# A change to a kernel

A Trainium2 kernel in raw Bass. Each change is traced through the code before it is run; then its result is given, and at the end why.

## The inputs

From the reference program:

~~~python
D_MODEL = 1024
BATCH = 1
SEQ = 512
DEPTH = 2
HEAD_DIM = 64
A_HEADS = 8
A_WIDTH = A_HEADS * HEAD_DIM
DILATED_PATTERNS = ((128, 1), (512, 4), (2048, 16))
DIL_BLOCK = 128
DIFF_HEADS = 4
DIFF_QK_WIDTH = 2 * DIFF_HEADS * HEAD_DIM
DIFF_V_DIM = 2 * HEAD_DIM
DIFF_V_WIDTH = DIFF_HEADS * DIFF_V_DIM
Q_BLOCK = 128
ATT_IN_WIDTH = 3 * A_WIDTH + 2 * DIFF_QK_WIDTH + DIFF_V_WIDTH
ATT_MIX_WIDTH = A_WIDTH + DIFF_V_WIDTH
ROPE_THETA = 10000.0
HGRN_EXPAND = 128
HGRN_HEADS = D_MODEL // HGRN_EXPAND
HGRN_KEY_DIM = HGRN_EXPAND
HGRN_VAL_DIM = D_MODEL // HGRN_HEADS
HGRN_FORGET_WIDTH = HGRN_HEADS * HGRN_KEY_DIM
HGRN_VAL_WIDTH = HGRN_HEADS * HGRN_VAL_DIM
REC_IN_WIDTH = 2 * HGRN_FORGET_WIDTH + 2 * HGRN_VAL_WIDTH
REC_MIX_WIDTH = HGRN_VAL_WIDTH
HGRN_CHUNK = 64
FFN_HIDDEN = (8 * D_MODEL + 3 * 256 - 1) // (3 * 256) * 256
N_ATT_LAYERS = (DEPTH + 1) // 2
N_REC_LAYERS = DEPTH // 2
NORM_EPS = 1e-6
NEG_INF = -1e30
_drawn_inputs = setup_inputs
def setup_inputs(seed: int = 0) -> dict:
    key = jax.random.key(seed)
    ks = jax.random.split(key, 12)
    def dense(k, shape, fan_in):
        return jax.random.normal(k, shape, jnp.float32) * fan_in ** -0.5
    x = jax.random.normal(ks[0], (BATCH, SEQ, D_MODEL), jnp.float32)
    norm_gains = 1.0 + 0.05 * jax.random.normal(ks[1], (DEPTH, 4, D_MODEL), jnp.float32)
    att_w_in = dense(ks[2], (N_ATT_LAYERS, D_MODEL, ATT_IN_WIDTH), D_MODEL)
    att_lambda = 0.1 * jax.random.normal(ks[3], (N_ATT_LAYERS, 4, HEAD_DIM), jnp.float32)
    att_subln = 1.0 + 0.05 * jax.random.normal(ks[4], (N_ATT_LAYERS, DIFF_V_DIM), jnp.float32)
    att_w_out = dense(ks[5], (N_ATT_LAYERS, ATT_MIX_WIDTH, D_MODEL), ATT_MIX_WIDTH)
    rec_w_in = dense(ks[6], (N_REC_LAYERS, D_MODEL, REC_IN_WIDTH), D_MODEL)
    rec_lower_bounds = 0.5 * jax.random.normal(ks[7], (N_REC_LAYERS, HGRN_FORGET_WIDTH), jnp.float32)
    rec_gnorm = 1.0 + 0.05 * jax.random.normal(ks[8], (N_REC_LAYERS, HGRN_VAL_DIM), jnp.float32)
    rec_w_out = dense(ks[9], (N_REC_LAYERS, REC_MIX_WIDTH, D_MODEL), REC_MIX_WIDTH)
    ffn_w_in = dense(ks[10], (DEPTH, D_MODEL, 2 * FFN_HIDDEN), D_MODEL)
    ffn_w_out = dense(ks[11], (DEPTH, FFN_HIDDEN, D_MODEL), FFN_HIDDEN)
    return {'x': x, 'norm_gains': norm_gains, 'att_w_in': att_w_in, 'att_lambda': att_lambda,
            'att_subln': att_subln, 'att_w_out': att_w_out, 'rec_w_in': rec_w_in,
            'rec_lower_bounds': rec_lower_bounds, 'rec_gnorm': rec_gnorm, 'rec_w_out': rec_w_out,
            'ffn_w_in': ffn_w_in, 'ffn_w_out': ffn_w_out}
def setup_inputs(seed=0):
    import zlib
    import numpy as np
    out = dict(_drawn_inputs(seed))
    spreads = {}
    factors = {'att_lambda': 6.858}
    for name, (base, spread) in spreads.items():
        noise = np.random.default_rng([zlib.crc32(name.encode()), seed]).standard_normal(out[name].shape)
        drawn = base * np.exp(spread * noise) if base else spread * noise
        out[name] = jnp.asarray(drawn.astype(out[name].dtype))
    for name, factor in factors.items():
        out[name] = (out[name] * factor).astype(out[name].dtype)
    return out
~~~

## The kernel

This version passes the check below. Parts that the changes do not touch are left out, as marked.

~~~python
from contextlib import ExitStack
import numpy as np
import concourse.bass as bass
from concourse import mybir
P = 128
F32 = mybir.dt.float32
F32R = mybir.dt.float32r
U8 = mybir.dt.uint8
ALU = mybir.AluOpType
ACT = mybir.ActivationFunctionType
AXX = mybir.AxisListType.X
D = 1024
T = 512
KT = D // P
TT = T // P
HD = 64
SCALE = HD ** -0.5
FFN = 2816
FT = FFN // P
UC = 256
# ... lines 21 to 27 left out
ATT_IN = 0
ATT_OUT = ATT_IN + 12
FFN_IN = (ATT_OUT + 4, ATT_OUT + 4 + 22 + 12 + 16 + 4)
FFN_OUT = (FFN_IN[0] + 22, FFN_IN[1] + 22)
REC_IN = FFN_OUT[0] + 12
# ... lines 33 to 37 left out
        self.sem, self.names, self.k = sem, names, 0
        self.at = {n: k + 1 for k, n in enumerate(names)}
        assert len(self.at) == len(names)
    def wait(self, eng, name, i=0):
        eng.wait_ge(self.sem, i * len(self.names) + self.at[name])
    def done(self, ins, name):
        assert self.names[self.k % len(self.names)] == name, (name, self.names[self.k % len(self.names)])
        self.k += 1
        ins.then_inc(self.sem, 1)
def trunk(nc, x, norm_gains, att_w_in, att_lambda, att_subln, att_w_out, rec_w_in,
          rec_lower_bounds, rec_gnorm, rec_w_out, ffn_w_in, ffn_w_out,
          cos_t, sin_t, mask_a, mask_b, ident_in, level_masks, out):
    with ExitStack() as ctx:
        def sb(name, shape, dt=F32):
            return ctx.enter_context(nc.sbuf_tensor(name, shape, dt))
        def sem(name):
            return ctx.enter_context(nc.semaphore(name))
# ... lines 55 to 57 left out
        bank = [ctx.enter_context(nc.psum_tensor(f"bank{i}", [P, T], F32)) for i in range(8)]
        xres = sb("xres", [P, KT, T])
        act_hi = sb("act_hi", [P, KT, T], F32R)
        (act_lo,) = phase(("act_lo", [P, KT, T], F32R))
# ... lines 62 to 65 left out
        ident = sb("ident", [P, P])
        ones = sb("ones", [P, P])
        eps_col = sb("eps_col", [P, 1])
        one_col = sb("one_col", [P, 1])
        pad = sb("pad", [P, 8])
        cols = sb("cols", [P, C_ALL])
        rB = sb("rB", [P, T])
        rM = sb("rM", [P, T])
        rT = sb("rT", [P, TT])
        ln_tmp = sb("ln_tmp", [P, T])
        lnT_tmp = sb("lnT_tmp", [P, TT])
        sq_ring = sb("sq_ring", [P, 2, T])
        xsq = sb("xsq", [P, T])
# ... lines 79 to 89 stand in the diff
             ("rinv", [P, 4, 4], F32), ("osq", [P, T], F32), ("oss", [P, 3, TT], F32),
             ("lam_in", [P, 4, HD], F32), ("lam_s", [P, 8], F32), ("colsrc", [P, P], F32))
        x_in = x_in[:, 0:1].rearrange("p a b c d t -> p (a b c d t)").rearrange("p (a b) -> p a b", a=TT)
        (mix_att,) = phase(("mix_att", [P, KT, T], F32))
        hid_hi, hid_lo, f_g, f_u = phase(
            ("hid_hi", [P, FT, T], F32R), ("hid_lo", [P, FT, T], F32R),
            ("f_g", [P, 2, T], F32), ("f_u", [P, T], F32))
# ... lines 97 to 114 left out
        unit_done = sem("unit_done")
        x_in_sem = [sem(f"x_in{t}") for t in range(TT)]
        rmask_ready = sem("rmask_ready")
        ident_in_sem, small_in, rope_in, masks_in, rmask_in = (
            sem("ident_in"), sem("small_in"), sem("rope_in"), sem("masks_in"), sem("rmask_in"))
        setup = sem("setup")
        colsT, colsR = sem("colsT"), sem("colsR")
        lam_v, lam_a, lam_t = sem("lam_v"), sem("lam_a"), sem("lam_t")
        xT_done = sem("xT_done")
        x_new = sem("x_new")
        x_hi, x_lo = sem("x_hi"), sem("x_lo")
        x_sq, x_acc = sem("x_sq"), sem("x_acc")
        stat_mm, stat_ln, r_ready = sem("stat_mm"), sem("stat_ln"), sem("r_ready")
        m_evac, m_acc = sem("m_evac"), sem("m_acc")
        m_mm, m_ln, rM_ready, m_scaled = sem("m_mm"), sem("m_ln"), sem("rM_ready"), sem("m_scaled")
# ... lines 130 to 135 stand in the diff
        pT_act, pT_dve, pv_done, rinv_done, o_done = (
            sem("pT_act"), sem("pT_dve"), sem("pv_done"), sem("rinv_done"), sem("o_done"))
        oT_done, oa_hi, oa_lo = sem("oT_done"), sem("oa_hi"), sem("oa_lo")
        bw_done, bn_a, bn_v = sem("bw_done"), sem("bn_a"), sem("bn_v")
        yT_done, y_copied, y_out_sem = sem("yT_done"), sem("y_copied"), sem("y_out_sem")
        ffn_v = [sem("ffn_v0"), sem("ffn_v1")]
        ffn_a = [sem("ffn_a0"), sem("ffn_a1")]
        lb_v, lb_a = sem("lb_v"), sem("lb_a")
        rv_evac = sem("rv_evac")
        s_qf = sem("qf_evac")
        hg_v, hg_a, hg_p = sem("hg_v"), sem("hg_a"), sem("hg_p")
# ... lines 147 to 150 left out
        fview = lambda ap: ap.bitcast(F32)
# ... lines 152 to 165 left out
        def split_hi(act, pair, slot, halves=False):
            if isinstance(pair, int) and pair * 2 + slot >= UNITS:
                return
            if not (isinstance(pair, int) and pair == 0):
                act.wait_ge(unit_done, pair * 2 + (slot - 1))
            act.wait_ge(raw_in[slot], pair * 16 + 16)
            nc.scalar.activation(of_unit(whi, slot, halves), of_unit(raw, slot, halves), ACT.Copy).then_inc(w_hi, 1)
        def split_lo(dve, pair, slot, halves=False):
            if isinstance(pair, int) and pair * 2 + slot >= UNITS:
                return
            dve.wait_ge(w_hi, pair * 2 + slot + 1)
            nc.vector.tensor_tensor(of_unit(wlo, slot, halves), of_unit(raw, slot, halves),
                                    fview(of_unit(whi, slot, halves)), ALU.subtract).then_inc(w_lo, 1)
        def unit_features(pe, pair, slot, nk, hi, lo, banks, k0=0, first=True, last=True,
                          rope_cols=False, ready=None, free=None):
            pe.wait_ge(w_lo, pair * 2 + slot + 1)
            if free is not None:
                pe.wait_ge(*free)
            for k in range(nk):
                if ready is not None:
                    pe.wait_ge(ready[0], ready[1] + k0 + k + 1)
                for m in range(2):
                    if rope_cols:
                        pick = lambda w: w[:, slot].rearrange("p k n -> p (k n)")[:, (m * KT + k) * P:(m * KT + k + 1) * P]
                    else:
                        pick = lambda w: w[:, slot, k, m * P:(m + 1) * P]
                    o = bank[banks + m][:, :]
                    nc.tensor.matmul(o, pick(whi), hi[:, k0 + k, :], start=first and k == 0, stop=False)
                    nc.tensor.matmul(o, pick(whi), lo[:, k0 + k, :], start=False, stop=False)
                    mm = nc.tensor.matmul(o, pick(wlo), hi[:, k0 + k, :], start=False,
                                          stop=last and k == nk - 1)
            mm.then_inc(unit_done, 1)
        def unit_tokens(pe, pair, slot, banks, ready=None, free=None):
            pe.wait_ge(w_lo, pair * 2 + slot + 1)
            if free is not None:
                pe.wait_ge(*free)
            for k in range(KT):
                if ready is not None:
                    pe.wait_ge(ready[0], ready[1] + k + 1)
                for t in range(TT):
                    o = bank[banks + t // 2][:, (t % 2) * UC:(t % 2 + 1) * UC]
                    a_hi, a_lo = (a[:, k, t * P:(t + 1) * P] for a in (act_hi, act_lo))
                    nc.tensor.matmul(o, a_hi, whi[:, slot, k, :], start=k == 0 and t % 2 == 0,
                                     stop=False, skip_group_check=True)
                    nc.tensor.matmul(o, a_lo, whi[:, slot, k, :], start=False, stop=False,
                                     skip_group_check=True)
                    mm = nc.tensor.matmul(o, a_hi, wlo[:, slot, k, :], start=False,
                                          stop=k == KT - 1, skip_group_check=True)
            mm.then_inc(unit_done, 1)
# ... lines 215 to 278 left out
        def post_dve(dve, b, mix):
            dve.wait_ge(rM_ready, b)
            for c in range(KT + 2):
                if c < KT:
                    nc.vector.scalar_tensor_tensor(out=mix[:, c, :], in0=mix[:, c, :], scalar=gain(2 * b - 1, c),
                                                   in1=rM[:, :], op0=ALU.mult, op1=ALU.mult).then_inc(m_scaled, 1)
                if 1 <= c <= KT:
                    dve.wait_ge(m_scaled, KT * (b - 1) + c)
                    nc.vector.tensor_tensor(xres[:, c - 1, :], xres[:, c - 1, :], mix[:, c - 1, :],
                                            ALU.add).then_inc(x_new, 1)
                if c >= 2 and b < 4:
                    tile_lo(dve, b, c - 2)
        block = ctx.enter_context(nc.Block())
        @block.sync
        def _(sp):
# ... lines 294 to 321 stand in the diff
                w1, w2 = ffn_w_in[layer], ffn_w_out[layer]
                with sp.Fori(0, FFN // UC) as i:
                    load(sp, i + FFN_IN[layer] // 2, 0, weight_rows(w1, 0, KT, i * UC))
                    load(sp, i + FFN_IN[layer] // 2, 1, weight_rows(w1, 0, KT, i * UC + FFN))
                with sp.Fori(0, 2) as i:
# ... lines 327 to 363 left out
        qf = REC_IN // 2 + 2
        bw = Steps(bw_done, ["rinv", "lrinv", "scaled", "w"])
        bn = Steps(bn_v, ["ss", "o"])
        bna = Steps(bn_a, ["sq", "ln", "r"])
        FV = ["g0", "g1", "u0", "h0", "u1", "h1", "lo0", "lo1"]
# ... lines 369 to 380 stand in the diff
            tr = nc.tensor.transpose
            pe.wait_ge(ident_in_sem, 16)
            pe.wait_ge(small_in, 16 * 5)
            tr(bank[7][:, 0:C_ALL], colsrc[0:C_ALL, :], ident[0:C_ALL, 0:C_ALL]).then_inc(colsT, 1)
            for c in range(KT):
                if c >= 4:
                    pe.wait_ge(x_new, c - 3)
                for t in range(TT):
                    if c == 0:
                        pe.wait_ge(x_in_sem[t], 16)
                    last = tr(bank[c % 4][:, t * P:(t + 1) * P], x_in[:, t, c * P:(c + 1) * P], ident[:, :])
                last.then_inc(xT_done, 1)
            pe.wait_ge(setup, 1)
            pe.wait_ge(lam_v, 3)
            mm(bank[6][:, 0:1], ones[0:1, :], lam_s[0:1, 4:5], start=True, stop=True).then_inc(lam_t, 1)
            def qk_pair(p):
                for s in range(2):
                    first = isinstance(p, int) and p == 0
                    unit_features(pe, p, s, KT, act_hi, act_lo, 2 * s, rope_cols=True,
                                  ready=(x_lo, 0) if first and s == 0 else None,
                                  free=(x_new, 8) if first else (rope_mul, p * 2 + (s - 1)))
                    if first and s == 0:
                        stat_pe(pe, 0)
# ... lines 404 to 492 stand in the diff
                post_pe(pe, b)
            def ffn(layer):
                b = 1 + 2 * layer
                fv = fvs[layer]
                def pair(i):
                    peeled = isinstance(i, int)
                    for s in range(2):
                        unit_features(pe, i + FFN_IN[layer] // 2, s, KT, act_hi, act_lo, 2 * s,
                                      ready=(x_lo, KT * b) if peeled and s == 0 else None,
                                      free=None if peeled else (fv.sem, i * len(fv.names) - (len(fv.names) - fv.at["g1" if s == 0 else "u1"])))
# ... lines 503 to 507 left out
                with pe.Fori(0, 2) as i:
                    for v in range(6):
                        m, kc = divmod(v, 3)
                        nk = min(8, FT - 8 * kc)
                        if kc == 0:
                            fv.wait(pe, "u1", FFN // UC - 1)
                            if m == 0:
                                pe.wait_ge(m_evac, i * 4 + KT * b - 2) if b else None
                            else:
                                pe.wait_ge(m_evac, i * 4 + KT * b)
                        fv.wait(pe, "lo1", (8 * kc + nk) // 2 - 1)
# ... lines 519 to 525 stand in the diff
                            ready=(x_lo, 2 * KT) if u == 0 else None,
                            free=(rv_evac, u - 1) if u >= 2 else (m_evac, 2 * KT))
                if u == 0:
                    stat_pe(pe, 2)
            def qf_pair(j):
                for s in range(2):
                    unit_features(pe, j + (REC_IN // 2 + 2), s, KT, act_hi, act_lo, 2 * s,
                                  free=(rv_evac, 3 + s) if isinstance(j, int) else (s_qf, j * 2 + (s - 1)))
            def heads(j):
                for a in range(2):
                    ev.wait(pe, "ke", j)
                    for c in range(3):
                        last = tr(bank[4 + a][:, c * P:(c + 1) * P], ke_sb[:, a, c * P:(c + 1) * P], ident[:, :])
# ... lines 539 to 636 left out
        def _(act):
# ... lines 638 to 656 left out
            act.wait_ge(lam_v, 2)
            A(lam_s[0:1, 2:4], lam_s[0:1, 0:2], ACT.Exp).then_inc(lam_a, 1)
            split_hi(act, 0, 1, True)
            stat_act(act, 0)
            split_hi(act, 1, 0, True)
            with act.Fori(1, 3) as p:
                split_hi(act, p, 1, True)
# ... lines 664 to 742 stand in the diff
                        split_hi(act, base // 2 + u // 2 + 1, 0)
                post_act(act, b)
            def ffn(layer):
                b = 1 + 2 * layer
                fv, fa = fvs[layer], fas[layer]
                base = FFN_IN[layer] // 2
                def pair(i):
# ... lines 750 to 783 left out
            for u in range(4):
                pair = REC_IN // 2 + u // 2
                if u % 2 == 0:
                    split_hi(act, pair, 1)
                if u == 0:
# ... lines 789 to 795 stand in the diff
            blocks = lambda ap, L: flat(ap).rearrange("p (b h t) -> p b h t", h=2, t=L)
            def level_exps(j, ls):
                for l in ls:
# ... lines 799 to 872 left out
        def _(dve):
# ... lines 874 to 876 left out
            def waited(dve):
                turn[0] += 1
                k = turn[0] % 8
                V.memset(pad[:, k:k + 1], 0.0)
# ... lines 881 to 923 left out
            split_lo(dve, 4, 1)
            split_lo(dve, 5, 0)
            split_lo(dve, 5, 1)
            split_lo(dve, 6, 0)
            def scores_out(n_slot, b, msk, i, stat, count):
                N = (i + 1) * P
# ... lines 930 to 1016 stand in the diff
            def ffn(layer):
                b = 1 + 2 * layer
                fv, fa = fvs[layer], fas[layer]
                base = FFN_IN[layer] // 2
                def pair(i):
                    split_lo(dve, i + base, 1)
                    if isinstance(i, int):
                        dve.wait_ge(r_ready, b + 1)
                    dve.wait_ge(unit_done, i * 2 + (FFN_IN[layer] + 1))
# ... lines 1026 to 1225 left out
    half = HD // 2
# ... lines 1227 to 1252 left out
~~~

## The check

Each version is built for the chip and then run in the instruction-level simulator with its race detector on. The run must end, and the outputs must be finite and agree with the reference within bounds. A version can fail by a data race, a semaphore race, a deadlock, NaN or inf, wrong values, a read of memory that it has not written, or a refusal by the build. The simulator fills memory that was never written with NaN and refuses most reads of bytes that still belong to an earlier tile.

## Change 1, to the kernel above

~~~diff
--- before.py
+++ after.py
@@ -79,11 +79,11 @@
         (msq,) = (sb("msq", [P, T]),)
         rope, vtok, qk_st, mskA, mskB, cosr, sinr, rtmp = phase(
             ("rope", [P, 4, 2, 2, T], F32), ("vtok", [P, TT, D], F32),
-            ("qk_st", [HD, 2, 2, T], F32), ("mskA", [P, T], F32), ("mskB", [P, T], F32),
+            ("qk_st", [P, 2, 2, T], F32), ("mskA", [P, T], F32), ("mskB", [P, T], F32),
             ("cosr", [P, T], F32), ("sinr", [P, T], F32), ("rtmp", [P, 2, 4, T], F32))
         (x_in, _v, _q, _ma, _mb, negs, prob, probT, o_st, rsum, nmax, rinv, osq, oss, lam_in,
          lam_s, colsrc) = phase(
-             ("x_in", [P, 2, 2, 2, 2, T], F32), ("_v", [P, TT, D], F32), ("_q", [HD, 2, 2, T], F32),
+             ("x_in", [P, 2, 2, 2, 2, T], F32), ("_v", [P, TT, D], F32), ("_q", [P, 2, 2, T], F32),
              ("_ma", [P, T], F32), ("_mb", [P, T], F32),
              ("negs", [P, 4, T], F32), ("prob", [P, 4, T], F32), ("probT", [P, 2, T], F32),
              ("o_st", [P, 2, TT, P], F32), ("rsum", [P, 4, 4], F32), ("nmax", [P, 4, 4], F32),
@@ -130,6 +130,7 @@
         rope_tab, rope_mul, rope_out, v_evac = (
             sem("rope_tab"), sem("rope_mul"), sem("rope_out"), sem("v_evac"))
         qk_in = [sem("qk_in0"), sem("qk_in1")]
+        qd_in = [sem("qd_in0"), sem("qd_in1")]
         bsc_done, bneg_done, bp_done, bT_done, bT_act, bpv_done = (
             sem("bsc_done"), sem("bneg_done"), sem("bp_done"), sem("bT_done"), sem("bT_act"), sem("bpv_done"))
         sc_done, neg_done, p_done, pT_done = sem("sc_done"), sem("neg_done"), sem("p_done"), sem("pT_done")
@@ -294,28 +295,35 @@
             for t in range(TT):
                 sp.dma_start(x_in[:, t, :], x[0, t * P:(t + 1) * P, :]).then_inc(x_in_sem[t], 16)
             w = att_w_in[0]
+            def stage(h, slot, into):
+                r, q = h % 4, h % 2
+                for half in range(2):
+                    d = HD * q + 32 * half
+                    sp.dma_start(qk_st[d:d + 32, slot, :, :],
+                                 rope[32 * r:32 * r + 32, h // 4, :, half, :]).then_inc(into, 16)
             for pair, (a, b) in enumerate(((0, 512), (256, 768), (1536, 2048), (1792, 2304),
                                            (1024, 1280), (2560, 2816))):
                 load(sp, pair, 0, weight_rows(w, 0, KT, a))
                 load(sp, pair, 1, weight_rows(w, 0, KT, b))
+                if pair == 3:
+                    sp.wait_ge(rope_out, 4)
+                    stage(0, 0, qk_in[0])
+                    stage(1, 0, qk_in[1])
             load(sp, ATT_OUT // 2, 0, weight_rows(att_w_out[0], 0, KT, 0))
             load(sp, ATT_OUT // 2, 1, weight_rows(att_w_out[0], 0, KT, UC))
-            def stage(r, pair):
-                for half in range(2):
-                    sp.dma_start(
-                        qk_st[32 * half:32 * half + 32, r % 2, :, :],
-                        rope[32 * r:32 * r + 32, bass.ds(pair, 1), :, half, :]
-                        .rearrange("p a q t -> p (a q) t")).then_inc(qk_in[r % 2], 16)
             sp.wait_ge(rope_out, 16)
-            stage(0, 0)
-            stage(1, 0)
-            with sp.Fori(0, 2) as g:
-                for n, r in enumerate((2, 3, 0, 1)):
-                    sp.wait_ge(sc_done, g * 16 + 4 * (n + 1))
-                    stage(r, g + (1 if n >= 2 else 0))
-            for h in range(10, 16):
-                sp.wait_ge(bsc_done, 8 * ((h - 10) // 2) + 7 + h % 2)
-                stage(h % 4, h // 4)
+            stage(8, 1, qd_in[1])
+            stage(9, 1, qd_in[1])
+            for h in range(2, 8):
+                sp.wait_ge(sc_done, 4 * (h - 1))
+                stage(h, 0, qk_in[h % 2])
+            for d in range(1, 4):
+                if d == 1:
+                    sp.wait_ge(sc_done, 32)
+                else:
+                    sp.wait_ge(bsc_done, 8 * (d - 1))
+                for q in range(2):
+                    stage(8 + 2 * d + q, (d + 1) % 2, qd_in[(d + 1) % 2])
             load(sp, ATT_OUT // 2 + 1, 0, weight_rows(att_w_out[0], 0, KT, 2 * UC))
             load(sp, ATT_OUT // 2 + 1, 1, weight_rows(att_w_out[0], 0, KT, 3 * UC))
             for layer in range(2):
@@ -369,12 +377,19 @@
         FA = ["s0", "s1", "hi0", "hi1"]
         fvs = [Steps(v, FV) for v in ffn_v]
         fas = [Steps(v, FA) for v in ffn_a]
-        def a_pT_wait(eng, g, n):
+        def a_step_scores(j, n, scores, b_scores):
+            if n + 3 < 8:
+                scores(j, n + 3)
+            elif not isinstance(j, int):
+                scores(j + 1, n - 5)
+            elif n in (5, 7):
+                b_scores((n - 5) // 2)
+        def a_pT_wait(eng, j, n):
             r, i = divmod(n, 4)
             if i == 3:
-                eng.wait_ge(pT_dve, g * 4 + (r + 1))
+                eng.wait_ge(pT_dve, j * 2 + (r + 1))
             else:
-                eng.wait_ge(pT_act, g * 12 + (3 * r + i + 1))
+                eng.wait_ge(pT_act, j * 6 + (3 * r + i + 1))
         @block.tensor
         def _(pe):
             mm = nc.tensor.matmul
@@ -404,89 +419,94 @@
             qk_pair(0)
             with pe.Fori(1, 4) as p:
                 qk_pair(p)
-            for s in range(4):
-                unit_tokens(pe, 4 + s // 2, s % 2, 2 * (s % 2),
-                            free=(rope_mul, 7 + s) if s < 2 else (v_evac, s - 1))
-            def a_scores(g, n):
+            def a_scores(j, n):
                 r, i = divmod(n, 4)
                 if i == 0:
-                    pe.wait_ge(qk_in[r % 2], g * 64 + 32 * (r // 2 + 1))
-                if n >= 2:
-                    pe.wait_ge(neg_done, g * 16 + (n - 1))
-                mm(bank[n % 2][:, 0:(i + 1) * P], qk_st[:, r % 2, 0, i * P:(i + 1) * P],
-                   qk_st[:, r % 2, 1, 0:(i + 1) * P], start=True, stop=True).then_inc(sc_done, 1)
-            def a_transposes(g, n):
-                i = n % 4
-                pe.wait_ge(p_done, g * 16 + (n + 1))
-                if n >= 2:
-                    a_pT_wait(pe, g, n - 2)
+                    pe.wait_ge(qk_in[r], j * 32 + 32)
+                h = slice(HD * r, HD * r + HD)
+                mm(bank[n % 4][:, 0:(i + 1) * P], qk_st[h, 0, 0, i * P:(i + 1) * P],
+                   qk_st[h, 0, 1, 0:(i + 1) * P], start=True, stop=True).then_inc(sc_done, 1)
+            def a_transposes(j, n):
+                pe.wait_ge(p_done, j * 8 + (n + 1))
+                for k in range(n % 4 + 1):
+                    last = tr(bank[4 + 2 * (n % 2)][:, k * P:(k + 1) * P], prob[:, n % 4, k * P:(k + 1) * P], ident[:, :])
+                last.then_inc(pT_done, 1)
+            def a_values(j, n):
+                r, i = divmod(n, 4)
+                a_pT_wait(pe, j, n)
+                if i == 0:
+                    pe.wait_ge(o_done, j * 2 + (r + 1))
                 for k in range(i + 1):
-                    last = tr(bank[2 + n % 2][:, k * P:(k + 1) * P], prob[:, n % 4, k * P:(k + 1) * P], ident[:, :])
-                last.then_inc(pT_done, 1)
-            def a_values(g, n):
-                r, i = divmod(n, 4)
-                a_pT_wait(pe, g, n)
-                if i == 0 and r >= 2:
-                    pe.wait_ge(o_done, g * 4 + (r - 1))
+                    last = mm(bank[5][:, (r * TT + i) * HD:(r * TT + i + 1) * HD], probT[:, n % 2, k * P:(k + 1) * P],
+                              vtok[:, k, bass.ds(j * (2 * HD) + r * HD, HD)], start=k == 0, stop=k == i)
+                last.then_inc(pv_done, 1)
+            def o_transposes(slot):
+                for i in range(TT):
+                    last = tr(bank[7][:, i * P:(i + 1) * P], o_st[:, slot, i, :], ident[:, :])
+                last.then_inc(oT_done, 1)
+            def b_scores(m):
+                d, i = divmod(m, 4)
+                slot = (d + 1) % 2
+                if i == 0:
+                    pe.wait_ge(qd_in[slot], 64 * (d // 2 + 1))
+                for s in range(2):
+                    h = slice(HD * s, HD * s + HD)
+                    mm(bank[2 * (m % 2) + s][:, 0:(i + 1) * P], qk_st[h, slot, 0, i * P:(i + 1) * P],
+                       qk_st[h, slot, 1, 0:(i + 1) * P], start=True, stop=True).then_inc(bsc_done, 1)
+            def b_transposes(m):
+                bw.wait(pe, "w", m)
+                if m:
+                    pe.wait_ge(bT_act, m)
+                for k in range(m % 4 + 1):
+                    last = tr(bank[4][:, k * P:(k + 1) * P], prob[:, 2 * (m % 2), k * P:(k + 1) * P], ident[:, :])
+                last.then_inc(bT_done, 1)
+            def b_values(m):
+                d, i = divmod(m, 4)
+                pe.wait_ge(bT_act, m + 1)
                 for k in range(i + 1):
-                    last = mm(bank[4 + r % 2][:, i * HD:(i + 1) * HD], probT[:, n % 2, k * P:(k + 1) * P],
-                              vtok[:, k, bass.ds(g * UC + r * HD, HD)], start=k == 0, stop=k == i)
-                last.then_inc(pv_done, 1)
-            def o_transposes(slot, b):
-                for i in range(TT):
-                    last = tr(bank[b][:, i * P:(i + 1) * P], o_st[:, slot, i, :], ident[:, :])
-                last.then_inc(oT_done, 1)
+                    last = mm(bank[5 + d % 2][:, i * P:(i + 1) * P], probT[:, m % 2, k * P:(k + 1) * P],
+                              vtok[:, k, 512 + d * P:512 + (d + 1) * P], start=k == 0, stop=k == i)
+                last.then_inc(bpv_done, 1)
+            def b_out(d):
+                bn.wait(pe, "o", d)
+                pe.wait_ge(oa_lo, 4 + d)
+                o_transposes(d % 2)
+            for u in range(4):
+                if u == 3:
+                    pe.wait_ge(rope_mul, 8)
+                    for n in range(3):
+                        a_scores(0, n)
+                unit_tokens(pe, 4 + u // 2, u % 2, 4 + 2 * (u % 2),
+                            free=((r_ready, 1), (lam_v, 4), (v_evac, 1), (v_evac, 2))[u])
             pe.wait_ge(v_evac, 4)
-            with pe.Fori(0, 2) as g:
-                for n in range(16 + 3):
-                    if n < 16:
-                        a_scores(g, n)
-                    if 2 <= n < 18:
-                        a_transposes(g, n - 2)
-                    if n >= 3:
-                        a_values(g, n - 3)
-                for h in range(2):
-                    pe.wait_ge(o_done, g * 4 + (2 * h + 2))
-                    o_transposes(h, 6 + h)
-                pe.wait_ge(oa_lo, g * 2 + 2)
-            def b_scores(g, n):
-                q, i = divmod(n, 4)
-                for s in range(2):
-                    if i == 0:
-                        pe.wait_ge(qk_in[s], g * 64 + (128 + 32 * (q + 1)))
-                    if n >= 2:
-                        pe.wait_ge(bneg_done, g * 16 + (2 * (n - 2) + s + 1))
-                    mm(bank[2 * (n % 2) + s][:, 0:(i + 1) * P], qk_st[:, s, 0, i * P:(i + 1) * P],
-                       qk_st[:, s, 1, 0:(i + 1) * P], start=True, stop=True).then_inc(bsc_done, 1)
-            def b_transposes(g, n):
-                i = n % 4
-                bw.wait(pe, "w", g * 8 + n)
-                if n >= 2:
-                    pe.wait_ge(bT_act, g * 8 + (n - 1))
-                for k in range(i + 1):
-                    last = tr(bank[4 + n % 2][:, k * P:(k + 1) * P], prob[:, 2 * (n % 2), k * P:(k + 1) * P], ident[:, :])
-                last.then_inc(bT_done, 1)
-            def b_values(g, n):
-                q, i = divmod(n, 4)
-                pe.wait_ge(bT_act, g * 8 + (n + 1))
-                for k in range(i + 1):
-                    last = mm(bank[6 + q][:, i * P:(i + 1) * P], probT[:, n % 2, k * P:(k + 1) * P],
-                              vtok[:, k, bass.ds(g * UC + (512 + q * P), P)], start=k == 0, stop=k == i)
-                last.then_inc(bpv_done, 1)
-            with pe.Fori(0, 2) as g:
-                for n in range(8 + 3):
-                    if n < 8:
-                        b_scores(g, n)
-                    if 2 <= n < 10:
-                        b_transposes(g, n - 2)
-                    if n >= 3:
-                        b_values(g, n - 3)
-                for q in range(2):
-                    bn.wait(pe, "o", g * 2 + q)
-                    o_transposes(q, 4 + q)
-                pe.wait_ge(oa_lo, g * 2 + 6)
-            def out_projection(base, ready, b):
+            def a_pair(j):
+                for n in range(8):
+                    a_transposes(j, n)
+                    a_step_scores(j, n, a_scores, b_scores)
+                    if n:
+                        a_values(j, n - 1)
+                a_values(j, 7)
+                pe.wait_ge(o_done, j * 2 + 4)
+                o_transposes(0)
+            with pe.Fori(0, 3) as j:
+                a_pair(j)
+            a_pair(3)
+            for m in range(16):
+                b_transposes(m)
+                if m + 2 < 16:
+                    b_scores(m + 2)
+                if m:
+                    b_values(m - 1)
+                if m % 4 == 2 and m > 2:
+                    b_out(m // 4 - 1)
+            b_values(15)
+            def out_projection(base, ready, b, before_last=None):
                 for u in range(4):
+                    if u == 0 and before_last is not None:
+                        unit_features(pe, base // 2, 0, KT - 1, act_hi, act_lo, 0, ready=ready, last=False)
+                        before_last()
+                        unit_features(pe, base // 2, 0, 1, act_hi, act_lo, 0, ready=ready, k0=KT - 1, first=False)
+                        continue
                     unit_features(pe, base // 2 + u // 2, u % 2, KT, act_hi, act_lo, 2 * (u % 2),
                                   ready=ready if u == 0 else None,
                                   free=(m_evac, KT * (b - 1) + 2 * (u - 1)) if u >= 2 else None)
@@ -519,7 +539,7 @@
                         unit_features(pe, i * 3 + (FFN_OUT[layer] // 2 + v // 2), v % 2, nk, hid_hi, hid_lo,
                                       2 * m, k0=8 * kc, first=kc == 0, last=kc == 2)
                 post_pe(pe, b + 1)
-            out_projection(ATT_OUT, (oa_lo, 0), 1)
+            out_projection(ATT_OUT, (oa_lo, 0), 1, lambda: b_out(3))
             ffn(0)
             for u in range(4):
                 unit_tokens(pe, REC_IN // 2 + u // 2, u % 2, 2 * (u % 2),
@@ -664,79 +684,84 @@
                 split_hi(act, p + 1, 0, True)
             split_hi(act, 3, 1, True)
             split_hi(act, 4, 0)
-            def tokens_evac(u, unit, dst, base, count, stat):
+            def tokens_evac(u, unit, dst, base, count, stat, banks):
                 act.wait_ge(r_ready, stat + 1)
                 act.wait_ge(unit_done, unit + 1)
                 for t in range(TT):
-                    last = A(dst[:, t, base:base + UC], bank[2 * (u % 2) + t // 2][:, (t % 2) * UC:(t % 2 + 1) * UC],
+                    last = A(dst[:, t, base:base + UC], bank[banks + 2 * (u % 2) + t // 2][:, (t % 2) * UC:(t % 2 + 1) * UC],
                              ACT.Copy, scale=rT[:, t:t + 1])
                 last.then_inc(count, 1)
+            def a_exp(j, n):
+                r, i = divmod(n, 4)
+                act.wait_ge(neg_done, j * 8 + (n + 1))
+                A(prob[:, n % 4, 0:(i + 1) * P], negs[:, n % 4, 0:(i + 1) * P], ACT.Exp, scale=-1.0,
+                  bias=nmax[:, 2 + r, i:i + 1], accum_out=rsum[:, 2 + r, i:i + 1]).then_inc(p_done, 1)
+            def a_pT(j, n):
+                N = (n % 4 + 1) * P
+                act.wait_ge(pT_done, j * 8 + (n + 1))
+                A(probT[:, n % 2, 0:N], bank[4 + 2 * (n % 2)][:, 0:N], ACT.Copy).then_inc(pT_act, 1)
+            def o_hi(c, count, scale=1.0):
+                act.wait_ge(oT_done, count)
+                A(act_hi[:, bass.ds(c, 1), :].rearrange("p a t -> p (a t)"), bank[7][:, :], ACT.Copy,
+                  scale=scale).then_inc(oa_hi, 1)
+            def b_exp(m):
+                d, i = divmod(m, 4)
+                for s in range(2):
+                    act.wait_ge(bneg_done, 2 * m + s + 1)
+                    k, row = 2 * (m % 2) + s, 2 * (d % 2) + s
+                    A(prob[:, k, 0:(i + 1) * P], negs[:, k, 0:(i + 1) * P], ACT.Exp, scale=-1.0,
+                      bias=nmax[:, row, i:i + 1], accum_out=rsum[:, row, i:i + 1]).then_inc(bp_done, 1)
+            def b_pT(m):
+                N = (m % 4 + 1) * P
+                act.wait_ge(bT_done, m + 1)
+                A(probT[:, m % 2, 0:N], bank[4][:, 0:N], ACT.Copy).then_inc(bT_act, 1)
+            def b_norm_sq(d):
+                act.wait_ge(bpv_done, 4 * (d + 1))
+                bna.done(A(osq[:, :], bank[5 + d % 2][:, :], ACT.Square), "sq")
+            def b_norm_rs(d):
+                bn.wait(act, "ss", d)
+                bna.done(A(oss[:, 1, :], oss[:, 0, :], ACT.Ln, scale=1.0 / P, bias=eps_col[:, :]), "ln")
+                bna.wait(act, "ln", d)
+                bna.done(A(oss[:, 2, :], oss[:, 1, :], ACT.Exp, scale=-0.5), "r")
             for u in range(4):
                 pair = 4 + u // 2
                 if u % 2 == 0:
                     split_hi(act, pair, 1)
-                tokens_evac(u, 8 + u, vtok, u * UC, v_evac, 0)
+                if u == 3:
+                    for n in range(3):
+                        a_exp(0, n)
+                tokens_evac(u, 8 + u, vtok, u * UC, v_evac, 0, 4)
                 if u % 2 == 0:
                     split_hi(act, pair + 1, 0)
-            def a_exp(g, n):
-                r, i = divmod(n, 4)
-                act.wait_ge(neg_done, g * 16 + (n + 1))
-                if n >= 4:
-                    act.wait_ge(pT_done, g * 16 + (n - 3))
-                A(prob[:, n % 4, 0:(i + 1) * P], negs[:, n % 2, 0:(i + 1) * P], ACT.Exp, scale=-1.0,
-                  bias=nmax[:, r, i:i + 1], accum_out=rsum[:, r, i:i + 1]).then_inc(p_done, 1)
-            def a_pT(g, n):
-                i = n % 4
-                act.wait_ge(pT_done, g * 16 + (n + 1))
-                if n >= 2:
-                    act.wait_ge(pv_done, g * 16 + (n - 1))
-                A(probT[:, n % 2, 0:(i + 1) * P], bank[2 + n % 2][:, 0:(i + 1) * P], ACT.Copy).then_inc(pT_act, 1)
-            def o_hi(c, b, count, scale=1.0):
-                act.wait_ge(oT_done, count)
-                A(act_hi[:, bass.ds(c, 1), :].rearrange("p a t -> p (a t)"), bank[b][:, :], ACT.Copy,
-                  scale=scale).then_inc(oa_hi, 1)
-            with act.Fori(0, 2) as g:
-                for n in range(16 + 2):
-                    if n < 16:
-                        a_exp(g, n)
-                    if n >= 2 and (n - 2) % 4 != 3:
-                        a_pT(g, n - 2)
-                for h in range(2):
-                    o_hi(g * 2 + h, 6 + h, g * 2 + (h + 1))
-            def b_exp(g, n):
-                q, i = divmod(n, 4)
-                for s in range(2):
-                    act.wait_ge(bneg_done, g * 16 + (2 * n + s + 1))
-                    if n >= 2:
-                        act.wait_ge(bT_done, g * 8 + (n - 1))
-                    A(prob[:, 2 * (n % 2) + s, 0:(i + 1) * P], negs[:, 2 * (n % 2) + s, 0:(i + 1) * P], ACT.Exp, scale=-1.0,
-                      bias=nmax[:, 2 * q + s, i:i + 1], accum_out=rsum[:, 2 * q + s, i:i + 1]).then_inc(bp_done, 1)
-            def b_pT(g, n):
-                i = n % 4
-                act.wait_ge(bT_done, g * 8 + (n + 1))
-                if n >= 2:
-                    act.wait_ge(bpv_done, g * 8 + (n - 1))
-                A(probT[:, n % 2, 0:(i + 1) * P], bank[4 + n % 2][:, 0:(i + 1) * P], ACT.Copy).then_inc(bT_act, 1)
-            def b_norm(g, q):
-                act.wait_ge(bpv_done, g * 8 + 4 * (q + 1))
-                bna.done(A(osq[:, :], bank[6 + q][:, :], ACT.Square), "sq")
-                bn.wait(act, "ss", g * 2 + q)
-                bna.done(A(oss[:, 1, :], oss[:, 0, :], ACT.Ln, scale=1.0 / P, bias=eps_col[:, :]), "ln")
-                bna.wait(act, "ln", g * 2 + q)
-                bna.done(A(oss[:, 2, :], oss[:, 1, :], ACT.Exp, scale=-0.5), "r")
-            with act.Fori(0, 2) as g:
-                for n in range(8 + 3):
-                    if n < 8:
-                        b_exp(g, n)
-                    if 2 <= n < 10:
-                        b_pT(g, n - 2)
-                    if n in (7, 10):
-                        b_norm(g, (n - 7) // 3)
-                for q in range(2):
-                    o_hi(g * 2 + (4 + q), 4 + q, g * 2 + (5 + q), scale=lam_s[:, 6:7])
+            def a_pair(j):
+                for n in range(8):
+                    if n % 4 != 3:
+                        a_pT(j, n)
+                    a_step_scores(j, n, a_exp, b_exp)
+                o_hi(j, j + 1)
+            with act.Fori(0, 3) as j:
+                a_pair(j)
+            a_pair(3)
+            for m in range(16):
+                b_pT(m)
+                if m + 2 < 16:
+                    b_exp(m + 2)
+                if m == 4:
+                    split_hi(act, ATT_OUT // 2, 1)
+                if m >= 4:
+                    d = m // 4 - 1
+                    if m % 4 == 0:
+                        b_norm_sq(d)
+                    elif m % 4 == 1:
+                        b_norm_rs(d)
+                    elif m % 4 == 2:
+                        o_hi(4 + d, 5 + d, scale=lam_s[:, 6:7])
+            b_norm_sq(3)
+            b_norm_rs(3)
+            o_hi(7, 8, scale=lam_s[:, 6:7])
             def out_projection(base, b, mix):
                 for u in range(4):
-                    if u % 2 == 0:
+                    if u == 2 or u == 0 and base != ATT_OUT:
                         split_hi(act, base // 2 + u // 2, 1)
                     mixer_evac_act(act, b, mix, base + u, 2 * u, 2 * (u % 2))
                     if u % 2 == 0:
@@ -789,7 +814,7 @@
                     stat_act(act, 2)
                     act.wait_ge(lb_v, 1)
                     A(lb[:, 1, :], lb[:, 0, :], ACT.Exp).then_inc(lb_a, 1)
-                tokens_evac(u, REC_IN + u, rv, u * UC, rv_evac, 2)
+                tokens_evac(u, REC_IN + u, rv, u * UC, rv_evac, 2, 0)
                 if u % 2 == 0:
                     split_hi(act, pair + 1, 0)
             flat = lambda ap: ap.rearrange("p a t -> p (a t)")
@@ -930,87 +955,98 @@
                 V.tensor_tensor_reduce(out=negs[:, n_slot, 0:N], in0=bank[b][:, 0:N], in1=msk[:, T - N:T],
                                        scale=-SCALE, scalar=3e38, op0=ALU.add, op1=ALU.min,
                                        accum_out=stat).then_inc(count, 1)
-            def a_neg(g, n):
+            def a_neg(j, n):
                 r, i = divmod(n, 4)
-                dve.wait_ge(sc_done, g * 16 + (n + 1))
-                if n >= 2:
-                    dve.wait_ge(p_done, g * 16 + (n - 1))
-                waited(dve)
-                scores_out(n % 2, n % 2, mskA, i, nmax[:, r, i:i + 1], neg_done)
-            def a_pT(g, n):
-                dve.wait_ge(pT_done, g * 16 + (n + 1))
-                dve.wait_ge(pv_done, g * 16 + (n - 1))
-                V.tensor_copy(probT[:, n % 2, :], bank[2 + n % 2][:, :]).then_inc(pT_dve, 1)
-            def a_out(g, r):
-                dve.wait_ge(p_done, g * 16 + 4 * (r + 1))
-                V.reciprocal(rinv[:, r, :], rsum[:, r, :]).then_inc(rinv_done, 1)
-                dve.wait_ge(rinv_done, g * 4 + (r + 1))
-                dve.wait_ge(pv_done, g * 16 + 4 * (r + 1))
-                TTo(o_st[:, r // 2, :, HD * (r % 2):HD * (r % 2 + 1)],
-                    bank[4 + r % 2][:, 0:TT * HD].rearrange("p (i d) -> p i d", i=TT),
-                    rinv[:, r, :].unsqueeze(2).to_broadcast([P, TT, HD]), ALU.mult).then_inc(o_done, 1)
-            def o_lo(c, b, count, scale=1.0):
+                dve.wait_ge(sc_done, j * 8 + (n + 1))
+                if not isinstance(j, int):
+                    waited(dve)
+                scores_out(n % 4, n % 4, mskA, i, nmax[:, 2 + r, i:i + 1], neg_done)
+            def a_pT(j, n):
+                dve.wait_ge(pT_done, j * 8 + (n + 1))
+                V.tensor_copy(probT[:, n % 2, :], bank[4 + 2 * (n % 2)][:, :]).then_inc(pT_dve, 1)
+            def a_out(j, r):
+                dve.wait_ge(p_done, j * 8 + 4 * (r + 1))
+                V.reciprocal(rinv[:, 2 + r, :], rsum[:, 2 + r, :]).then_inc(rinv_done, 1)
+                dve.wait_ge(rinv_done, j * 2 + (r + 1))
+                dve.wait_ge(pv_done, j * 8 + 4 * (r + 1))
+                TTo(o_st[:, 0, :, HD * r:HD * (r + 1)],
+                    bank[5][:, r * TT * HD:(r + 1) * TT * HD].rearrange("p (i d) -> p i d", i=TT),
+                    rinv[:, 2 + r, :].unsqueeze(2).to_broadcast([P, TT, HD]), ALU.mult).then_inc(o_done, 1)
+            def o_lo(c, count, scale=1.0):
                 dve.wait_ge(oa_hi, count)
                 dst, hi = (t[:, bass.ds(c, 1), :].rearrange("p a t -> p (a t)") for t in (act_lo, act_hi))
-                STT(out=dst, in0=bank[b][:, :], scalar=scale, in1=fview(hi), op0=ALU.mult,
+                STT(out=dst, in0=bank[7][:, :], scalar=scale, in1=fview(hi), op0=ALU.mult,
                     op1=ALU.subtract).then_inc(oa_lo, 1)
+            def b_neg(m):
+                d, i = divmod(m, 4)
+                for s in range(2):
+                    dve.wait_ge(bsc_done, 2 * m + s + 1)
+                    k = 2 * (m % 2) + s
+                    scores_out(k, k, mskB, i, nmax[:, 2 * (d % 2) + s, i:i + 1], bneg_done)
+            def b_weights(m):
+                d, i = divmod(m, 4)
+                N, q = (i + 1) * P, d % 2
+                r0, r1 = rinv[:, 2 * q, i:i + 1], rinv[:, 2 * q + 1, i:i + 1]
+                p0, p1 = prob[:, 2 * (m % 2), 0:N], prob[:, 2 * (m % 2) + 1, 0:N]
+                dve.wait_ge(bp_done, 2 * m + 2)
+                bw.done(V.reciprocal(rinv[:, 2 * q:2 * q + 2, i], rsum[:, 2 * q:2 * q + 2, i]), "rinv")
+                bw.wait(dve, "rinv", m)
+                bw.done(TTo(r1, r1, lam_s[:, 5:6], ALU.mult), "lrinv")
+                bw.wait(dve, "lrinv", m)
+                bw.done(TS(p1, p1, r1, None, ALU.mult), "scaled")
+                bw.wait(dve, "scaled", m)
+                bw.done(STT(out=p0, in0=p0, scalar=r0, in1=p1, op0=ALU.mult, op1=ALU.subtract), "w")
+            def b_norm_sum(d):
+                bna.wait(dve, "sq", d)
+                bn.done(V.tensor_reduce(oss[:, 0, :], osq[:, :].rearrange("p (i d) -> p i d", i=TT),
+                                        axis=AXX, op=ALU.add), "ss")
+            def b_norm_out(d):
+                bna.wait(dve, "r", d)
+                bn.done(TTo(o_st[:, d % 2, :, :], bank[5 + d % 2][:, :].rearrange("p (i d) -> p i d", i=TT),
+                            oss[:, 2, :].unsqueeze(2).to_broadcast([P, TT, P]), ALU.mult), "o")
+            dve.wait_ge(lam_v, 4)
             dve.wait_ge(masks_in, 32)
             dve.wait_ge(rope_out, 16)
-            with dve.Fori(0, 2) as g:
-                for n in range(16 + 5):
-                    if n < 16:
-                        a_neg(g, n)
-                    if n >= 2 and n < 18 and (n - 2) % 4 == 3:
-                        a_pT(g, n - 2)
-                    if n >= 5 and (n - 5) % 4 == 3:
-                        a_out(g, (n - 5) // 4)
-                for h in range(2):
-                    o_lo(g * 2 + h, 6 + h, g * 2 + (h + 1))
-            def b_neg(g, n):
-                q, i = divmod(n, 4)
-                for s in range(2):
-                    dve.wait_ge(bsc_done, g * 16 + (2 * n + s + 1))
-                    if n >= 2:
-                        dve.wait_ge(bp_done, g * 16 + (2 * (n - 2) + s + 1))
-                    k = 2 * (n % 2) + s
-                    waited(dve)
-                    scores_out(k, k, mskB, i, nmax[:, 2 * q + s, i:i + 1], bneg_done)
-            def b_weights(g, n):
-                q, i = divmod(n, 4)
-                N = (i + 1) * P
-                r0, r1 = rinv[:, 2 * q, i:i + 1], rinv[:, 2 * q + 1, i:i + 1]
-                p0, p1 = prob[:, 2 * (n % 2), 0:N], prob[:, 2 * (n % 2) + 1, 0:N]
-                dve.wait_ge(bp_done, g * 16 + (2 * n + 2))
-                bw.done(V.reciprocal(rinv[:, 2 * q:2 * q + 2, i], rsum[:, 2 * q:2 * q + 2, i]), "rinv")
-                bw.wait(dve, "rinv", g * 8 + n)
-                bw.done(TTo(r1, r1, lam_s[:, 5:6], ALU.mult), "lrinv")
-                bw.wait(dve, "lrinv", g * 8 + n)
-                bw.done(TS(p1, p1, r1, None, ALU.mult), "scaled")
-                bw.wait(dve, "scaled", g * 8 + n)
-                bw.done(STT(out=p0, in0=p0, scalar=r0, in1=p1, op0=ALU.mult, op1=ALU.subtract), "w")
-            def b_norm(g, q):
-                bna.wait(dve, "sq", g * 2 + q)
-                bn.done(V.tensor_reduce(oss[:, 0, :], osq[:, :].rearrange("p (i d) -> p i d", i=TT),
-                                        axis=AXX, op=ALU.add), "ss")
-                bna.wait(dve, "r", g * 2 + q)
-                bn.done(TTo(o_st[:, q, :, :], bank[6 + q][:, :].rearrange("p (i d) -> p i d", i=TT),
-                            oss[:, 2, :].unsqueeze(2).to_broadcast([P, TT, P]), ALU.mult), "o")
-            dve.wait_ge(lam_v, 4)
-            with dve.Fori(0, 2) as g:
-                for n in range(8 + 3):
-                    if n < 8:
-                        b_neg(g, n)
-                    if 1 <= n < 9:
-                        b_weights(g, n - 1)
-                    if n in (7, 10):
-                        b_norm(g, (n - 7) // 3)
-                for q in range(2):
-                    o_lo(g * 2 + (4 + q), 4 + q, g * 2 + (5 + q), scale=lam_s[:, 6:7])
+            V.memset(pad[:, 0:1], 0.0).then_inc(o_done, 2)
+            for n in range(3):
+                a_neg(0, n)
+            def a_pair(j):
+                for n in range(8):
+                    if n % 4 == 3:
+                        a_pT(j, n)
+                    a_step_scores(j, n, a_neg, b_neg)
+                    if n == 4:
+                        a_out(j, 0)
+                a_out(j, 1)
+                o_lo(j, j + 1)
+            with dve.Fori(0, 3) as j:
+                a_pair(j)
+            a_pair(3)
+            b_weights(0)
+            for m in range(16):
+                if m + 1 < 16:
+                    b_weights(m + 1)
+                if m + 2 < 16:
+                    b_neg(m + 2)
+                if m == 4:
+                    split_lo(dve, ATT_OUT // 2, 1)
+                if m >= 4:
+                    d = m // 4 - 1
+                    if m % 4 == 0:
+                        b_norm_sum(d)
+                    elif m % 4 == 1:
+                        b_norm_out(d)
+                    elif m % 4 == 2:
+                        o_lo(4 + d, 5 + d, scale=lam_s[:, 6:7])
+            b_norm_sum(3)
+            b_norm_out(3)
+            o_lo(7, 8, scale=lam_s[:, 6:7])
             def out_projection(base, b, mix):
                 mixer_zero_dve(dve, b)
                 for u in range(4):
                     if u % 2 == 0:
-                        split_lo(dve, base // 2 + u // 2, 1)
+                        if u == 2 or base != ATT_OUT:
+                            split_lo(dve, base // 2 + u // 2, 1)
                         split_lo(dve, base // 2 + u // 2 + 1, 0)
                     mixer_sum_dve(dve, b, 2 * u)
                 post_dve(dve, b, mix)
~~~

### Trace

1. Hunks in order.
- qk_st and `_q` grow from HD to P partitions, with the same bytes per partition.
- New semaphores `qd_in`.
- SP staging: A heads go to slot 0 with the partition half set by h%2, and differential heads go to slots 1, 0, 1, 0.
- Helper `a_step_scores`; `a_pT_wait` is recounted per head pair.
- PE: the V units move to banks 4-7. A scores use banks 0-3, transposes 4 and 6, values bank 5, output transposes bank 7. B uses banks 0-3, 4, 5/6 and 7. `out_projection` may split unit 0 around `b_out(3)`.
- ACT and DVE: matching schedules, `split_hi`/`split_lo` of (6,1) moved to m == 4, and `o_done` pre-incremented by 2.

2. Staging. Each head's two DMAs add 32, and PE waits `qk_in[r] >= j*32 + 32`. Head 2 overwrites head 0 after `sc_done >= 4`, and head 7 overwrites head 5 after 24, when head 5's four scores are done. The differential pairs add 64 each. d=0 waits qd_in[1] at 64, d=1 qd_in[0] at 64, d=2 qd_in[1] at 128, d=3 qd_in[0] at 128. d=1 reuses slot 0 after `sc_done` 32, d=2 reuses slot 1 after `bsc_done` 8, d=3 reuses slot 0 after 16. The counts agree.

3. Are banks 0-2 free for the three early scores? PE waits `rope_mul` 8 first. The `qk_pair` guards show one count per unit, so all eight units have been read. DVE's first `a_neg` writes negs, which lies over cosr, sinr and rtmp, only after `rope_out` 16. V evacuations into vtok are counted by v_evac 4 before transposes use banks 4 and 6. The earlier users of banks 4-7 (statistics, columns) are partly in lines left out; nothing is claimed there.

4. A-head rings. `a_scores(j,n+3)` follows `a_transposes(j,n)`, which waits p_done n+1. So the bank, negs slot and prob slot of n-1 are free. At n=0 of trip 1 the score is n=3 on bank 3, last used by (0,7), whose p_done was awaited at n=7 of trip 0. For probT slot n%2, `a_values(n-2)` precedes `a_transposes(n)` on PE, and the Trainium skill on TensorE says matmuls start and complete in program order. These hold.

5. Bank 5 carries both heads of a pair: `bank[5][:, (r * TT + i) * HD:...]`. Is DVE's read of head 0 ordered against PE's writes of head 1? `a_out(j,0)` starts after pv_done j*8+4. `a_values(j,4)` waits `o_done >= j*2+2`. With the initial 2, that value is reached by the previous pair's second output; for j=0 it is the memset alone. `a_out(0,0)` would raise o_done to 3, which PE does not await. Its other wait, pT_act 4, comes from ACT. So PE writes columns 256-319 of bank 5 while DVE may read columns 0-255. The skill's PSUM page counts a TensorE write and a VectorE read of one bank and quadrant as a collision even at disjoint columns. This is a bank conflict that nothing orders. Byte ranges do not overlap here, so it shows only where the detector works by bank.

6. B rings. At step m PE does transposes(m), scores(m+2), values(m-1). `bw` "w" for m implies both exps of m and thus both negs, so banks 2*(m%2)+s and negs are free for m+2. Bank 4 waits `bT_act` m. Bank 5 for d=2 (first written at step 9) follows `b_out(0)` at step 6, and bank 6 for d=3 (step 13) follows `b_out(1)` at step 10. Bank 7 waits oa_lo 4+d. rsum and nmax rows alternate by d%2, and `a_out(3,1)` precedes `b_neg(4)` on DVE. No clash is seen.

7. Deadlock? At m=4 ACT waits bpv_done 4. PE reaches `b_values(3)` in step 4 after scores(6), and that needs only `w` of 4 and bT_act 4, both earlier. `split_hi(6,1)` waits unit_done 12 and a load that SP issues before its rope_out 16 wait. At m=6 `o_hi` waits oT_done 5 from `b_out(0)` in PE step 6. No cycle appears.

8. The split output unit. `unit_features(pe, base // 2, 0, KT - 1, ..., last=False)` runs k=0..6, then `before_last()`, then a second call runs k=7 with k0=7. What does each call signal? `unit_features` is printed in full and no hunk touches it. Its last line is `mm.then_inc(unit_done, 1)`, without a condition on `last`. Before this, 12 units (8 rope and 4 V) have been counted, so the first call raises unit_done to 13 and the second to 14, although both are unit 12. FFN_OUT also uses `last`, but each of its calls consumes its own weight unit, so one count per call is right there and wrong here.

9. Who waits on 13? ACT, in `out_projection` at u == 0, runs `split_hi(act, 7, 0)`: `act.wait_ge(unit_done, pair * 2 + (slot - 1))` = 13. It then writes whi slot 0. The wait is met after k=6. Remaining on PE are `b_out(3)`, the wait for oa_lo 8, and the k=7 matmuls, which read whi slot 0 again at columns of k=7.

10. Is ACT held by something else? ACT issues `o_hi(7, 8)`, then `mixer_evac_act` for unit 12 (body left out), then the split. `o_hi` is produced before DVE's `o_lo(7, 8)`, which gives PE its oa_lo 8; it does not await PE's k=7. raw_in[0] for pair 7 needs `split_lo(6,0)` and SP past its `bsc_done` 16 wait, both long before. In the printed lines, nothing but unit_done ties the split to the last matmuls, and that count is one early. If the evacuation also uses unit+1, as `tokens_evac` does, it reads banks 0 and 1 before k=7 is added.

11. Does the error fade? Every later unit_done count stays one ahead. For unit 13, whi slot 1 may be rewritten by `split_hi(7,1)`, whose wait of 14 is met before unit 13 runs. The early release continues through the FFN and recurrent units, so the weight ring and the evacuations lose their ordering. All increments come from PE in order, so this is an early count, not two increments competing for one wait.

12. Weighing. Space hardly changes and the operand partition halves agree. The `then_inc(o_done, 2)` on a memset is unusual, since the skill's overview speaks of compute semaphores stepping by 1, but no printed line shows a refusal. The bank 5 conflict comes earlier in time. The extra unit_done count is the firmer fault: it leaves reads and writes of the same whi bytes unordered on every schedule. Wrong values would follow as well, but the race detector should meet the unordered accesses first. A data race is the forecast.

Verdict before the run: it fails with a data race (chance of passing: 4 in 100).

### Result

The version failed with a data race.

~~~text
PsumBankConflict: PSUM bank conflict (core 0): DVE READ(bank5) and the earlier PE WRITE(bank5) both use PSUM bank 5, partitions 0-31, and nothing orders them: the earlier instruction is PE instruction #840 and engine DVE is only synchronized with PE instructions through #836.
Prior Instruction I-1214 :  PE Matmult out=[dt.float32@bank5_set+256:[[512, 128], [1, 64]]] in=[dt.float32@vtok_set:R[PE_tmp_1212][[4096, 128], [1, 64]], dt.float32@probT_set:[[1024, 128], [1, 128]]] start_tensor_calc=True stop_tensor_calc=True tile_size=(128, 128) tile_position=(0, 0)  update:S[pv_done]++1
Current Instruction I-6147 : DVE TensorTensor wait:S[pv_done]>=R[DVE_tmp_6112] out=[dt.float32@o_st_set:[[1024, 128], [128, 4], [1, 64]]] in=[dt.float32@bank5_set:[[512, 128], [1, 256]], dt.float32@rinv_set+8:[[16, 128], [1, 4], [0, 64]]] op=AluOpType.mult  update:S[o_done]++1
~~~

## Trying a fix

Step 5 found this: I-1214 (PE #840) is `a_values(0, 4)` at bank5+256, and I-6147 is `a_out(0, 0)`, synchronized only through #836. Head 1 must await `o_done` `j*2+3`. Step 8's extra `unit_done` count is mended too: one count per weight unit.

~~~diff
--- before.py
+++ after.py
@@ -179,5 +179,5 @@
                                     fview(of_unit(whi, slot, halves)), ALU.subtract).then_inc(w_lo, 1)
         def unit_features(pe, pair, slot, nk, hi, lo, banks, k0=0, first=True, last=True,
-                          rope_cols=False, ready=None, free=None):
+                          rope_cols=False, ready=None, free=None, count=True):
             pe.wait_ge(w_lo, pair * 2 + slot + 1)
             if free is not None:
@@ -196,5 +196,6 @@
                     mm = nc.tensor.matmul(o, pick(wlo), hi[:, k0 + k, :], start=False,
                                           stop=last and k == nk - 1)
-            mm.then_inc(unit_done, 1)
+            if count:
+                mm.then_inc(unit_done, 1)
         def unit_tokens(pe, pair, slot, banks, ready=None, free=None):
             pe.wait_ge(w_lo, pair * 2 + slot + 1)
@@ -436,5 +437,5 @@
                 a_pT_wait(pe, j, n)
                 if i == 0:
-                    pe.wait_ge(o_done, j * 2 + (r + 1))
+                    pe.wait_ge(o_done, j * 2 + (2 * r + 1))
                 for k in range(i + 1):
                     last = mm(bank[5][:, (r * TT + i) * HD:(r * TT + i + 1) * HD], probT[:, n % 2, k * P:(k + 1) * P],
@@ -504,5 +505,6 @@
                 for u in range(4):
                     if u == 0 and before_last is not None:
-                        unit_features(pe, base // 2, 0, KT - 1, act_hi, act_lo, 0, ready=ready, last=False)
+                        unit_features(pe, base // 2, 0, KT - 1, act_hi, act_lo, 0, ready=ready, last=False,
+                                      count=False)
                         before_last()
                         unit_features(pe, base // 2, 0, 1, act_hi, act_lo, 0, ready=ready, k0=KT - 1, first=False)
~~~

DVE reaches `a_out(j, 0)` after `a_neg(j, 7)`, whose scores PE issues at n=4, before `a_values(j, 4)` at n=5, so the new wait closes no cycle. `unit_done` is then 13 only after k=7, and FFN_OUT keeps its count per call. No space changes. The remaining risk is a later fault in left-out lines, such as the banks of the output statistics, or one hidden behind the first; the printed rings of the differential heads recount cleanly. Chance of passing: 84 in 100.

The patched version gave wrong values.

~~~text
output 0 (1, 512, 1024): relative error 3.547e-01 (under 2e-2 is asked for); farthest at (0, 452, 51): 4.3943939208984375 for -0.27399665117263794
~~~

### A second try, on top of the first

The bank conflict and every race are gone; the first patch fell short, because a fault in values was hidden behind them. The message names only output 0, relative error 0.3547. `out_projection` splits unit 12 and passes `k0=KT - 1` with `nk=1`. In `unit_features` the activations are `hi[:, k0 + k, :]`, so chunk 7, but `pick` takes `w[:, slot, k, ...]` with k=0, so weight rows 0-127. Chunk 7 of the mixed heads is multiplied by the weights of chunk 0. FFN_OUT also passes `k0`, but each of its calls has a weight unit of its own, whose blocks start at 0, so `k0` cannot simply be added inside `pick`. The repair has to supply a separate block offset in the weight unit, used by the second half of the split only.

~~~diff
--- before.py
+++ after.py
@@ -179,5 +179,5 @@
                                     fview(of_unit(whi, slot, halves)), ALU.subtract).then_inc(w_lo, 1)
         def unit_features(pe, pair, slot, nk, hi, lo, banks, k0=0, first=True, last=True,
-                          rope_cols=False, ready=None, free=None, count=True):
+                          rope_cols=False, ready=None, free=None, count=True, w0=0):
             pe.wait_ge(w_lo, pair * 2 + slot + 1)
             if free is not None:
@@ -190,5 +190,5 @@
                         pick = lambda w: w[:, slot].rearrange("p k n -> p (k n)")[:, (m * KT + k) * P:(m * KT + k + 1) * P]
                     else:
-                        pick = lambda w: w[:, slot, k, m * P:(m + 1) * P]
+                        pick = lambda w: w[:, slot, w0 + k, m * P:(m + 1) * P]
                     o = bank[banks + m][:, :]
                     nc.tensor.matmul(o, pick(whi), hi[:, k0 + k, :], start=first and k == 0, stop=False)
@@ -508,5 +508,6 @@
                                       count=False)
                         before_last()
-                        unit_features(pe, base // 2, 0, 1, act_hi, act_lo, 0, ready=ready, k0=KT - 1, first=False)
+                        unit_features(pe, base // 2, 0, 1, act_hi, act_lo, 0, ready=ready, k0=KT - 1, first=False,
+                                      w0=KT - 1)
                         continue
                     unit_features(pe, base // 2 + u // 2, u % 2, KT, act_hi, act_lo, 2 * (u % 2),
~~~

With `w0=KT - 1` the second call multiplies `hi` and `lo` of chunk 7 by block 7 of `whi` and `wlo`; all other calls keep offset 0. Waits, counts and space stay as they were, and block 7 was loaded and split with the rest of unit 12. The head, value and output indices of both attention parts recount to the former ones, so what remains is a second value fault in lines left out. Chance of passing: 95 in 100.

The patched version passed the check.

The pass confirms the patch as a whole, which was not run on a chip: it cures the bank conflict and the wrong weight block. The single `unit_done` count was put in together with the new `o_done` wait. That wait gives up the overlap of `a_out(j, 0)` with head 1's first value matmul. Another place to mend is the bank: all eight are in use, so head 1 in another bank would need waits against that bank's other users.

## Why change 1 failed

The deciding rule goes by bank: a TensorE write and a VectorE read of one bank and quadrant conflict whatever the columns, unless something orders them. Before the change neighbouring heads used `bank[4 + r % 2]`, and a head came back to a bank only after the `o_done` of the head two before it.

The second and third runs, whose programs differ only in `w0`, showed another rule: a call that resumes a weight unit in the middle needs an offset into the weights as well as into the activations. Before the change each call of `out_projection` took all eight blocks of a unit, so both began at 0.

A run on a chip would be harmed by the first fault if the accesses overlap in time, with an error status and wrong reads (not run). The wrong block would give wrong values there too.

The trace in hindsight. Step 5 found the reported conflict, with the right matmul, columns 256-319 and the missing `o_done` wait. Step 12 then wrongly ranked it below the `unit_done` count as the less firm fault: nothing orders the bank 5 accesses either, and they are what the run reported. The doubt about a detector that "works by bank" is settled: it does.

Steps 8 and 9 are false on weights: "a second call runs k=7" and "at columns of k=7". Only the activations are at 7; the weights were read at block 0. The trace missed that fault; the second run gave the wrong values, and the pass with `w0` tied them to it.

The early `unit_done` count (13, then 14) follows from the printed lines, but no run reported it: the first stopped earlier, and the first try had already removed it.

The `then_inc(o_done, 2)` doubt closes: the patched version keeps it and passes. Steps 3 and 10 rest partly on left-out lines.

To carry over. When two heads' accumulators are packed into different columns of one PSUM bank, check that each evacuation read is ordered against the other head's matmul writes, because the conflict goes by bank and partitions. When a unit is split into two calls, recount its completion increments and recompute the weight index separately from the activation index.
